# A change to a kernel

A Trainium2 kernel in raw Bass. Each change is traced through the code before it is run; then its result is given, and at the end why.

## The inputs

From the reference program:

~~~python
D_MODEL = 1024
BATCH = 1
SEQ = 512
DEPTH = 1
CHUNK = 64
N_HEADS_A = 4
HEAD_DIM_A = 64
WIDTH_A = N_HEADS_A * 2 * HEAD_DIM_A
Q_BLOCK = 128
N_HEADS_B = 8
HEAD_DIM_B = 64
WIDTH_B = N_HEADS_B * HEAD_DIM_B
N_PREV_CHUNKS = 8
REL_CLIP = 128
IN_COLS = 3 * WIDTH_A + 3 * WIDTH_B + 2 * D_MODEL
N_EXPERTS = 32
TOP_K = 4
D_FF = 1024
SWIGLU_ALPHA = 1.702
SWIGLU_LIMIT = 7.0
EXPERT_BLOCK = 128
DEEPNORM_ALPHA = (2 * DEPTH) ** 0.25
DEEPNORM_BETA = (8 * DEPTH) ** -0.25
LN_EPS = 1e-5
HEAD_DIM = D_MODEL // 16
NSA_HEADS = 6
NSA_KV_GROUPS = 2
NSA_HPG = NSA_HEADS // NSA_KV_GROUPS
CMP_BLOCK = 32
CMP_STRIDE = 16
CMP_HIDDEN = 2 * HEAD_DIM
SLC_BLOCK = 64
SLC_TOPN = 16
WINDOW = 512
NSA_QBLOCK = 64
FORCE_BONUS = 1000.0
NEG_BIG = -1e30
LB_FLOOR = 1e-30
SB_HEADS = 4
SB_QBLOCK = 128
HG_HEADS = 6
HG_KDIM = HEAD_DIM
HG_VDIM = HEAD_DIM
HG_CHUNK = 64
NUM_BUCKETS = 32
MAX_DISTANCE = 128
D_NSA = NSA_HEADS * HEAD_DIM
D_KV = NSA_KV_GROUPS * HEAD_DIM
D_SB = SB_HEADS * HEAD_DIM
def setup_inputs(seed=0):
    out = dict(first_inputs(seed))
    for name, value in second_inputs(seed + 1).items():
        if name != "x":
            out[name + "_2"] = value
    return out
def setup_inputs(seed=0):
    import zlib
    import numpy as np
    out = dict(_drawn_inputs(seed))
    spreads = {}
    factors = {'b_gate': 8.0,
     'lambda_q1': 24.477,
     'lambda_k1': 3.869,
     'lambda_q2': 4.906,
     'lambda_k2': 6.718,
     'subln_w': 5.452,
     'rel_bias': 8.0,
     'w_branch_b': 3.459,
     'b_router': 8.0,
     'b_exp_in': 8.0,
     'b_exp_out': 8.0,
     'cmp_pos_2': 8.0,
     'w_ck1_2': 5.547,
     'w_ck2_2': 5.529,
     'hg_norm_w_2': 5.943,
     'rel_bias_2': 5.089,
     'ln_b_2': 2.667}
    for name, (base, spread) in spreads.items():
        noise = np.random.default_rng([zlib.crc32(name.encode()), seed]).standard_normal(out[name].shape)
        drawn = base * np.exp(spread * noise) if base else spread * noise
        out[name] = jnp.asarray(drawn.astype(out[name].dtype))
    for name, factor in factors.items():
        out[name] = (out[name] * factor).astype(out[name].dtype)
    return out
~~~

## The kernel

This version passes the check below. Parts that the changes do not touch are left out, as marked.

~~~python
import concourse.bass as bass
from concourse import mybir
from contextlib import ExitStack
F32 = mybir.dt.float32
BF16 = mybir.dt.bfloat16
F32R = mybir.dt.float32r
I32 = mybir.dt.int32
U32 = mybir.dt.uint32
ALU = mybir.AluOpType
ACT = mybir.ActivationFunctionType
AX = mybir.AxisListType
ds = bass.ds
P = 128
D = 1024
S = 512
NT = S // P
NK = D // P
NEG = -1e30
# ... lines 19 to 22 left out
HD = 64
# ... lines 24 to 30 left out
C_ID, C_GT, C_LT, C_ONE, C_IOTA, C_DIST, C_P, C_END = 0, 128, 256, 384, 512, 640, 1152, 1160
Q2, KC2, VC2, KS2, VS2, KW2, VW2, G2, Z2 = 0, 384, 512, 640, 768, 896, 1024, 1152, 1170
SBQ, SBK, SBV, SBZ = 1554, 1810, 2066, 2322
HGQ, HGF, HGI, HGZ = 2578, 2962, 3346, 3730
NSA_J = 3
N_CMP = 31
BW = 896
def column_tiles(w, first, width=P):
# ... lines 39 to 41 left out
HG_UNITS, HG_W = 3, 384
def overlaid(nc, stack, name, shape):
    whole = stack.enter_context(nc.sbuf_tensor(name, shape, F32))
# ... lines 45 to 48 left out
class Stage:
# ... lines 50 to 56 left out
    def sb(self, name, shape, dt=F32):
        return self.stack.enter_context(self.nc.sbuf_tensor(f"{self.name}_{name}", shape, dt))
    def overlaid(self, name, shape):
        return overlaid(self.nc, self.stack, f"{self.name}_{name}", shape)
    def sem(self, name):
        if self.spent is None:
            return self.stack.enter_context(self.nc.semaphore(f"{self.name}_{name}"))
        self.spent.append(self.nc.alloc_semaphore(f"{self.name}_{name}"))
        return self.spent[-1]
# ... lines 66 to 73 left out
    def counted(self, **counts):
        for name, count in counts.items():
            self.done[name] += count
# ... lines 77 to 80 left out
    def __init__(self, hi, lo, whole=None):
        self.hi, self.lo, self.whole = hi, lo, whole
    def __getitem__(self, key):
        return Split(self.hi[key], self.lo[key])
def split_product(nc, out, lhs, rhs, start, stop):
    nc.tensor.matmul(out, lhs.hi, rhs.hi, start=start, stop=False)
    nc.tensor.matmul(out, lhs.hi, rhs.lo, start=False, stop=False)
    return nc.tensor.matmul(out, lhs.lo, rhs.hi, start=False, stop=stop)
def split_lower(engine, raw, upper, lower):
    return engine.tensor_tensor(lower, raw, upper.bitcast(F32), ALU.subtract)
NORM_SEMS = ("gain_in", "shift_in", "var_ready", "std_ready", "normed", "transposed", "copied", "hi_copied")
# ... lines 92 to 118 left out
        gain_in, shift_in, var_ready, std_ready, normed, transposed, copied, hi_copied = (k.norm[x] for x in NORM_SEMS)
# ... lines 120 to 189 left out
    k.norm.counted(var_ready=1)
# ... lines 191 to 211 left out
            load_ahead(sp, k, column_tiles(A["w_in"][0], 2 * WA, 512))
# ... lines 213 to 262 left out
    b = dict(scores=st.sb("scores", [P, 4, S]), pt=st.sb("pt", [P, 3, S]), nm=st.sb("nm", [P, 4]),
             l=st.sb("l", [P, 4]), tiles_done=k.attention.done["scored"], out_done=k.attention.done["out_copied"])
    b.update((name, k.attention[name]) for name in ATTENTION_SEMS)
    return b
def attention_pe(nc, pe, k, items, b, u, between=()):
    N, between = items.n, list(between)
    per_step = -(-len(between) // (N + PV_LAG - BETWEEN_LAG))
    at = b["tiles_done"] + u * N
# ... lines 271 to 292 left out
            if it["first"] and (n == 0 or items.tiles[n - 1]["i"] != it["i"]):
# ... lines 294 to 301 left out
def attention_dve(nc, dve, k, items, b, u, copy_out):
    N = items.n
    at = b["tiles_done"] + u * N
# ... lines 305 to 322 left out
                nc.vector.scalar_tensor_tensor(out=e, in0=it["bias"](u), scalar=0.1 * NEG, in1=e,
                                               op0=ALU.is_gt, op1=ALU.mult)
# ... lines 325 to 334 left out
def attention_act(nc, act, k, items, b, u):
    N = items.n
    at = b["tiles_done"] + u * N
    for t in range(N + COPY_LAG):
        if t < N:
            s = b["scores"][:, t % 4, 0:items.tiles[t]["keys"]]
# ... lines 341 to 365 left out
UNIT_SEMS = ("w_in", "w_hi", "w_split", "projected", "evacuated", "v_hi", "v_lo", "v_ps", "v_sb", "zeroed")
def heads_stage(nc, name, k, units, load, projections, items, values, place, copy_out, keys=None):
    with Stage(nc, name) as st:
# ... lines 369 to 372 left out
        w_in, w_hi, w_split, projected, evacuated, v_hi, v_lo, v_ps, v_sb, zeroed = (k.units[x] for x in UNIT_SEMS)
# ... lines 374 to 399 left out
            def project(u, n, c):
                if c == 0:
                    pe.wait_ge(w_split, split0 + u * projections + n + 1)
                last = split_product(nc, k.bank[BANKS[n]][:, :], w[:, n, c, :], k.x_parts[:, c, :],
                                     c == 0, c == NK - 1)
                if c == NK - 1:
                    last.then_inc(projected, 1)
# ... lines 407 to 426 left out
        def _(act):
# ... lines 428 to 440 left out
            with act.Fori(0, units) as u:
                act.wait_ge(projected, projected0 + u * projections + projections)
                for m in range(2):
                    rows = slice(HD * m, HD * m + HD)
                    last = nc.scalar.activation(place["q"][m][rows, :], k.bank[BANKS[0]][rows, :], ACT.Copy,
                                                scale=HD ** -0.5)
# ... lines 447 to 451 left out
        def _(dve):
            if values is not None:
                for h in range(4):
                    dve.wait_ge(v_hi, v0 + h + 1)
                    part = slice(2 * h, 2 * h + 2)
# ... lines 457 to 471 left out
    k.attention.counted(scored=units * items.n, out_copied=units * NT)
    k.units.counted(w_in=16 * k.loads_per_unit * units, w_split=units * projections, projected=units * projections,
                    evacuated=2 * units, zeroed=1, v_hi=NT if values is not None else 0)
def first_attention_stage(nc, name, k, w, first_q, first_k, bias, shared_v, scale, out):
    with Stage(nc, name + "_heads") as st:
        q, kt = [st.sb(f"q{m}", [P, S]) for m in range(2)], st.sb("kt", [P, S])
# ... lines 478 to 480 left out
        for i in range(NT):
            for m in range(2):
                col = 0 if shared_v else HD * m
                tiles.append(dict(
                    i=i, keys=(i + 1) * P, q=q[m][:, i * P:(i + 1) * P], kt=kt[:, 0:(i + 1) * P],
                    bias=lambda u, i=i, m=m: bias(u, m, (NT - 1 - i) * P, (i + 1) * P),
                    v=lambda u, j, col=col: v[:, ds(j, 1), ds(u * P + col, width)].rearrange("p o n -> p (o n)"),
                    out=(col, width), first=m == 0 or not shared_v, last=m == 1 or not shared_v, masked=False,
                    scale=lambda u, m=m: scale(m)))
# ... lines 490 to 497 left out
def transpose_heads_stage(nc, name, k, o, o_t, heads=0, weight=None, eps=LN_EPS, factor=1.0, ahead=None):
# ... lines 499 to 501 left out
    with Stage(nc, name) as st:
        ready, transposed, sum_ready, std_ready, weight_in, weight_ready, tile_out = (
            k.heads[x] for x in HEADS_SEMS)
        parts = isinstance(o_t, Split)
# ... lines 506 to 564 left out
    k.heads.counted(transposed=tiles, ready=1 if heads else 0)
# ... lines 566 to 569 left out
def merge_stage(nc, k, A, oa_t, ob_t, m_t):
# ... lines 571 to 573 left out
    with Stage(nc, "merge") as st:
# ... lines 575 to 580 left out
        w_in = [st.sem("w0_in"), st.sem("w1_in")]
# ... lines 582 to 599 left out
        def _(pool):
            def split(p, f):
# ... lines 602 to 721 left out
    k.output.counted(w0_in=1)
# ... lines 723 to 729 left out
def route_stage(nc, k, A, r):
    with Stage(nc, "route", k.spent) as st:
# ... lines 732 to 744 left out
        before = st.sb("before", [P, MAX_BLOCKS, NE])
        slots, token, row, isnone = (st.sb(n, [P, MAX_BLOCKS]) for n in ("slots", "token", "row", "isnone"))
        token_i = st.sb("token_i", [P, MAX_BLOCKS], I32)
        w_in, logits_ps = st.sem("w_in"), st.sem("logits_ps")
        exped, chosen_ready, counted = (st.sem(n) for n in ("exped", "chosen_ready", "counted"))
# ... lines 750 to 758 left out
        def _(sp):
            sp.dma_start(wr[:, :, :], A["w_router"][0].rearrange("(k p) n -> p k n", p=P)).then_inc(w_in, 16)
            sp.dma_start(br[:, :], row_broadcast(A["b_router"][0])).then_inc(w_in, 16)
            for g in range(3):
                rows = full[32 * g:32 * g + 32, :]
# ... lines 764 to 904 left out
    k.split.counted(lo_ready=1)
def experts_stage(nc, k, A, r):
    with Stage(nc, "moe", k.spent) as st:
# ... lines 908 to 917 left out
        used, hi_ready, lo_ready = st.sem("used"), st.sem("hi_ready"), st.sem("lo_ready")
        x_ps, x_hi_ready, x_lo_ready, sel_ready = (st.sem(n) for n in ("x_ps", "x_hi_ready", "x_lo_ready", "sel_ready"))
        g_ready, sg_ready, a_ready = (st.sem(n) for n in ("g_ready", "sg_ready", "a_ready"))
# ... lines 921 to 925 left out
        def each_block(eng, body, before=None):
# ... lines 927 to 1026 left out
        def _(act):
# ... lines 1028 to 1039 left out
            def body(q, p, j):
                for h in range(HALVES):
# ... lines 1042 to 1054 left out
                    if h in (5, 9):
                        half = (5, 9).index(h)
# ... lines 1057 to 1064 left out
        def _(dve):
            def tokens_lo(j):
                for half in range(2):
                    part = slice(4 * half, 4 * half + 4)
# ... lines 1069 to 1089 left out
            def activations_lo(j, half):
                part = slice(4 * half, 4 * half + 4)
# ... lines 1092 to 1113 left out
def combine_stage(nc, k, r, x):
    with Stage(nc, "combine") as st:
        ys = [st.sb(f"ys{i}", [P, TOPK, D]) for i in range(NT - 1)]
        first_added = st.sem("first_added")
        y_in = [st.sem(f"y{i}_in") for i in range(NT)]
        rows = k.y_slots[0:SLOTS, :].rearrange("(i p c) n -> i p c n", p=P, c=TOPK)
        block = st.block()
        @block.sync
        def _(sp):
            for i in range(NT):
                if i == NT - 1:
                    sp.wait_ge(first_added, 1)
                for c in (0, 2):
                    sp.dma_start(ys[i % (NT - 1)][:, c:c + 2, :], rows[i][:, c:c + 2, :]).then_inc(y_in[i], 16)
# ... lines 1128 to 1142 left out
def nsa_keys_stage(nc, k, A, n, scratch):
    w2 = A["w_in_2"][0]
    NW = P + (Z2 - VW2)
    h0, l0, p0, w0, c0 = (k.split.done[x] for x in ("hi_ready", "lo_ready", "projected", "w_in", "copied"))
    with Stage(nc, "nsakv") as st:
# ... lines 1148 to 1161 left out
        w_in, pos_in, table_in = k.split["w_in"], st.sem("pos_in"), st.sem("table_in")
        c1_in = [st.sem("ck1_in"), st.sem("cv1_in")]
        hi_ready, lo_ready = k.split["hi_ready"], k.split["lo_ready"]
        projected, evacuated, blocks = k.split["projected"], k.split["copied"], st.sem("blocks")
        hid_ps, arg_ready, tanh_ready, hid_ready = (st.sem(x) for x in ("hid_ps", "arg_ready", "tanh_ready", "hid_ready"))
        cmp_ps, nat_ps = st.sem("cmp_ps"), st.sem("nat_ps")
        block = st.block()
        @block.sync
        def _(sp):
# ... lines 1171 to 1176 left out
            sp.wait_ge(projected, p0 + 3)
            for g in range(2):
                sp.dma_start(w1[1][HD * g:HD * g + HD, :, :],
                             A["w_cv1_2"][0].rearrange("(l d) h -> d l h", d=HD)).then_inc(c1_in[1], 16)
            sp.wait_ge(table_in, 16)
        @block.scalar
        def _(act):
# ... lines 1184 to 1187 left out
            for g in range(2):
                act.dma_start(w1[0][HD * g:HD * g + HD, :, :],
                              A["w_ck1_2"][0].rearrange("(l d) h -> d l h", d=HD)).then_inc(c1_in[0], 16)
# ... lines 1191 to 1193 left out
            for c in range(4):
                if c == 3:
                    act.wait_ge(w_in, w0 + 48)
                nc.scalar.copy(up[c][:, :, :], raws[c]).then_inc(hi_ready, 1)
            nc.scalar.copy(up_nat[:, :, :], wnat[:, :, :]).then_inc(hi_ready, 1)
            for c, dst in enumerate((src[0], src[1], n.ks_t, n.kw_t)):
                act.wait_ge(projected, p0 + c + 1)
                nc.scalar.copy(dst[:, :], k.bank[c][:, :]).then_inc(evacuated, 1)
# ... lines 1202 to 1208 left out
            nc.scalar.activation(th[:, :], t[:, :], ACT.Tanh, scale=0.7978845608028654).then_inc(tanh_ready, 1)
        @block.tensor
        def _(pe):
            for c in range(4):
                pe.wait_ge(lo_ready, l0 + c + 1)
                for f in range(NK):
                    last = split_product(nc, k.bank[c][:, :], w[c][:, f, :], k.x_parts[:, f, :], f == 0, f == NK - 1)
                last.then_inc(projected, 1)
            pe.wait_ge(lo_ready, l0 + 5)
# ... lines 1218 to 1222 left out
            pe.wait_ge(evacuated, c0 + 4)
            for c in range(2):
                pe.wait_ge(c1_in[c], (64, 32)[c])
                pe.wait_ge(blocks, c + 1)
                for g, bank in enumerate((2, 3)):
                    rows, cols = slice(HD * g, HD * g + HD), slice(c * N_CMP, (c + 1) * N_CMP)
                    for l in range(32):
                        last = nc.tensor.matmul(k.bank[bank][:, cols], w1[c][rows, l, :], blk[c][rows, l, :],
# ... lines 1231 to 1233 left out
            for g in range(2):
                nc.tensor.matmul(k.bank[0][HD * g:HD * g + HD, 0:N_CMP], wc2[0][:, :],
                                 act_h[:, g * N_CMP:(g + 1) * N_CMP], start=True, stop=True)
                last = nc.tensor.matmul(k.bank[1][0:N_CMP, HD * g:HD * g + HD],
# ... lines 1238 to 1241 left out
        def _(dve):
            for c in range(4):
                dve.wait_ge(hi_ready, h0 + c + 1)
                split_lower(nc.vector, raws[c], up[c][:, :, :], w[c].lo).then_inc(lo_ready, 1)
            dve.wait_ge(hi_ready, h0 + 5)
            split_lower(nc.vector, wnat[:, :, :], up_nat[:, :, :], w_nat.lo).then_inc(lo_ready, 1)
            dve.wait_ge(pos_in, 32)
            for c in range(2):
                dve.wait_ge(evacuated, c0 + c + 1)
                by_block = src[c][:, :].rearrange("p (n b) -> p b n", b=16)
                for a in range(2):
                    last = nc.vector.tensor_tensor(
                        blk[c][:, 16 * a:16 * a + 16, :], by_block[:, :, a:a + N_CMP],
                        pos[:, 16 * a:16 * a + 16].unsqueeze(2).to_broadcast([P, 16, N_CMP]), ALU.add)
                last.then_inc(blocks, 1)
            dve.wait_ge(hid_ps, 1)
            for g, bank in enumerate((2, 3)):
                nc.vector.tensor_copy(hid[:, :].rearrange("p (c g n) -> p c g n", c=2, g=2)[:, :, g, :],
                                      k.bank[bank][:, 0:2 * N_CMP].rearrange("p (c n) -> p c n", c=2))
            dve.drain()
            nc.vector.tensor_tensor(t[:, :], hid[:, :], hid[:, :], ALU.mult)
            dve.drain()
            nc.vector.tensor_scalar(t[:, :], t[:, :], 0.044715, 1.0, ALU.mult, ALU.add)
            dve.drain()
            nc.vector.tensor_tensor(t[:, :], t[:, :], hid[:, :], ALU.mult).then_inc(arg_ready, 1)
            dve.wait_ge(tanh_ready, 1)
            nc.vector.tensor_scalar(th[:, :], th[:, :], 1.0, 0.5, ALU.add, ALU.mult)
            dve.drain()
            nc.vector.tensor_tensor(act_h[:, :], th[:, :], hid[:, :], ALU.mult).then_inc(hid_ready, 1)
            dve.wait_ge(cmp_ps, 1)
            nc.vector.tensor_copy(n.kc_t[:, :], k.bank[0][:, 0:N_CMP])
            nc.vector.tensor_copy(n.vc[:, :], k.bank[1][0:N_CMP, 0:P])
    k.split.counted(hi_ready=5, lo_ready=5, projected=4, w_in=48, copied=4)
def nsa_attention_stage(nc, k, A, n, out):
    w2 = A["w_in_2"][0]
    with Stage(nc, "nsa_heads") as st:
        q = [st.sb(f"q{g}", [P, S]) for g in range(2)]
        tiles = []
        for i in range(NT):
            for g in range(2):
                for br in range(3):
                    keys = N_CMP if br == 0 else (i + 1) * P
                    kt = (n.kc_t, n.ks_t, n.kw_t)[br]
                    if br == 0:
                        first = BW - 481 - P * i
                        cols = slice(first, first + 16 * (N_CMP - 1) + 1, 16)
                    else:
                        cols = slice((NT - 1 - i) * P, S)
                    if br == 0:
                        def value(u, j, g=g):
                            return n.vc[0:N_CMP, HD * g:HD * g + HD]
                    else:
                        def value(u, j, g=g, v=(None, n.vs, n.vw)[br]):
                            return v[:, j, HD * g:HD * g + HD]
                    tiles.append(dict(
                        i=i, keys=keys, q=q[g][:, i * P:(i + 1) * P], kt=kt[:, 0:keys],
                        bias=lambda u, g=g, cols=cols: n.table[:, ds(u + 3 * g, 1), cols]
                            .rearrange("p o n -> p (o n)"),
                        v=value, out=(HD * g, HD), first=br == 0, last=br == 2, masked=br == 0 and i == 0,
                        scale=lambda u, i=i, c=9 * g + br: n.gates[:, i, ds(u * 3 + c, 1)]))
        out4 = out.rearrange("p i (g d) -> p i g d", g=2)
        def load(sp, u, raw):
            return [sp.dma_start(raw[:, 0, :, HD * g:HD * g + HD], column_tiles(w2, Q2 + 192 * g + u * HD, HD))
                    for g in range(2)]
        def copy_out(u, i):
            return nc.vector.tensor_copy(out4[:, i, :, ds(u * HD, HD)],
                                         k.bank[5 + i % 2][:, 0:P].rearrange("p (g d) -> p g d", g=2))
        k.loads_per_unit = 2
        heads_stage(nc, "nsa", k, NSA_J, load, 1, Items(tiles), None, dict(q=q), copy_out)
def negative_abs(nc, out, x, floor):
    return nc.vector.scalar_tensor_tensor(out=out, in0=floor, scalar=2.0, in1=x, op0=ALU.mult, op1=ALU.subtract)
# ... lines 1313 to 1336 stand in the diff
            sp.wait_ge(projected, p0 + 4)
# ... lines 1338 to 1470 stand in the diff
    with Stage(nc, "hgates") as st:
        raw_q, q_lower = st.overlaid("raw_q", [P, NK, HG_W])
        raws = [k.ahead[:, :, 0:HG_W], raw_q[:, :, :], k.ahead[:, :, 0:HG_W]]
        lowers = [k.ahead_lower[:, :, 0:HG_W], q_lower[:, :, :], k.ahead_lower[:, :, 0:HG_W]]
        up = [st.sb(f"up{x}", [P, NK, HG_W], F32R)[:, :, :] for x in "fq"]
        up.append(up[0])
        w = [Split(u, lower) for u, lower in zip(up, lowers)]
        ls, t1, t2 = h.qe, h.kd_t, h.kd
        zeros = st.sb("zeros", [P, P])
        q_in, v_in, hi_ready, lo_ready = k.split["w_in"], k.split["late_in"], k.split["hi_ready"], k.split["lo_ready"]
        arg_ready, act_done, kd_ps = (st.sem(x) for x in ("arg_ready", "act_done", "kd_ps"))
        projected, q_sb = k.split["projected"], k.split["copied"]
        edge_exp, kd_ready = st.sem("edge_exp"), st.sem("kd_ready")
        block = st.block()
        @block.sync
        def _(sp):
            sp.dma_start(raws[1], column_tiles(w2, HGQ, HG_W)).then_inc(q_in, 16)
            sp.wait_ge(projected, p0 + HG_UNITS)
            sp.dma_start(raws[2], column_tiles(w2, HGI, HG_W)).then_inc(v_in, 16)
        @block.tensor
        def _(pe):
            for n in range(2):
                pe.wait_ge(lo_ready, l0 + n + 1)
                for u in range(HG_UNITS):
                    for c in range(NK):
                        last = split_product(nc, k.bank[3 * n + u][:, :], w[n][:, c, u * P:(u + 1) * P],
                                             k.x_parts[:, c, :], c == 0, c == NK - 1)
                    last.then_inc(projected, 1)
            pe.wait_ge(lo_ready, l0 + 3)
            for i, bank in enumerate((6, 7, 3, 4)):
                if i == 2:
                    pe.wait_ge(q_sb, c0 + HG_UNITS)
                for c in range(NK):
                    last = split_product(nc, k.bank[bank][:, 0:HG_W], k.x_parts[:, c, i * P:(i + 1) * P],
                                         w[2][:, c, :], c == 0, c == NK - 1)
                last.then_inc(projected, 1)
            pe.wait_ge(kd_ready, 1)
            for u in range(HG_UNITS):
                for c in range(NT):
                    last = nc.tensor.transpose(k.bank[u][:, c * P:(c + 1) * P], h.kd[:, u, c * P:(c + 1) * P], k.ident)
                last.then_inc(kd_ps, 1)
        @block.scalar
        def _(act):
            for n, loaded in enumerate(((k.ahead_in, ahead_loads), (q_in, w0 + 16))):
                act.wait_ge(*loaded)
                nc.scalar.copy(up[n], raws[n]).then_inc(hi_ready, 1)
            act.wait_ge(arg_ready, 1)
            nc.scalar.activation(t1[:, :, :], t1[:, :, :], ACT.Exp)
            act.drain()
            nc.scalar.activation(t1[:, :, :], t1[:, :, :], ACT.Ln, bias=1.0).then_inc(act_done, 1)
            act.wait_ge(v_in, 16)
            nc.scalar.copy(up[2], raws[2]).then_inc(hi_ready, 1)
            for u in range(HG_UNITS):
                act.wait_ge(projected, p0 + HG_UNITS + u + 1)
                nc.scalar.copy(h.q[:, u, :], k.bank[3 + u][:, :]).then_inc(q_sb, 1)
            act.wait_ge(arg_ready, 2)
            nc.scalar.activation(t2[:, :, :], t2[:, :, :], ACT.Exp)
            nc.scalar.activation(h.key[:, :, :], h.key[:, :, :], ACT.Exp)
            act.drain()
            nc.scalar.activation(t2[:, :, :], t2[:, :, :], ACT.Ln, bias=1.0).then_inc(act_done, 1)
            for i, bank in enumerate((6, 7, 3, 4)):
                act.wait_ge(projected, p0 + 2 * HG_UNITS + i + 1)
                nc.scalar.copy(h.v[:, i, :], k.bank[bank][:, 0:HG_W])
            act.wait_ge(arg_ready, 3)
            nc.scalar.activation(h.kd[:, :, :], h.kd[:, :, :], ACT.Exp)
            nc.scalar.activation(h.eb[:, :, :], h.b[:, :, :], ACT.Exp).then_inc(edge_exp, 1)
            for u in range(HG_UNITS):
                act.wait_ge(kd_ps, u + 1)
                nc.scalar.copy(h.kd_t[:, u, :], k.bank[u][:, :])
        @block.vector
        def _(dve):
            nc.vector.memset(zeros[:, :], 0.0)
            def lower(n):
                dve.wait_ge(hi_ready, h0 + n + 1)
                split_lower(nc.vector, raws[n], up[n], w[n].lo).then_inc(lo_ready, 1)
            lower(0)
            lower(1)
            for u in range(HG_UNITS):
                dve.wait_ge(projected, p0 + u + 1)
                nc.vector.tensor_scalar(ls[:, u, :], k.bank[u][:, :], 0.0, None, ALU.min)
                dve.drain()
                negative_abs(nc, t1[:, u, :], k.bank[u][:, :], ls[:, u, :])
                nc.vector.tensor_tensor(h.key[:, u, :], ls[:, u, :], k.bank[u][:, :], ALU.subtract)
# ... lines 1554 to 1556 left out
            nc.vector.tensor_tensor(ls[:, :, :], ls[:, :, :], t1[:, :, :], ALU.subtract)
            nc.vector.tensor_tensor(h.key[:, :, :], h.key[:, :, :], t1[:, :, :], ALU.subtract)
# ... lines 1559 to 1579 left out
            dve.wait_ge(q_sb, c0 + HG_UNITS)
            nc.vector.tensor_tensor(h.qe[:, :, :], h.eb[:, :, :], h.q[:, :, :], ALU.mult)
    k.split.counted(hi_ready=3, lo_ready=3, projected=2 * HG_UNITS + NT, w_in=16, copied=HG_UNITS)
def hgrn_stage(nc, k, h, out):
    LEVELS = 8
    with Stage(nc, "hg") as st:
# ... lines 1586 to 1590 left out
        kd_t, qe, picked = st.sb("kd_t", [P, S]), st.sb("qe", [P, S]), st.sem("picked")
        diff_ready, lev_exp, lev_ready, lev_ps, lev_done = (st.sem(x) for x in (
            "diff_ready", "lev_exp", "lev_ready", "lev_ps", "lev_done"))
        grown, states_ready, o_ps, o_sb = (st.sem(x) for x in ("grown", "states_ready", "o_ps", "o_sb"))
        block = st.block()
        @block.gpsimd
        def _(pool):
            nc.gpsimd.memset(pool_carrier[:, :], 0.0)
            pool.drain()
            with pool.Fori(0, HG_UNITS) as u:
                pool.wait_ge(o_sb, u + 1)
# ... lines 1602 to 1606 left out
        def _(pe):
            with pe.Fori(0, HG_UNITS) as u:
                pe.wait_ge(o_sb, u + 1)
# ... lines 1610 to 1627 left out
                for c in range(NT):
                    chunk = slice(c * P, (c + 1) * P)
                    for m in range(2):
                        rows = slice(HD * m, HD * m + HD)
                        to = k.bank[5][:, c * P + HD * m:c * P + HD * m + HD]
# ... lines 1633 to 1636 left out
                last.then_inc(o_ps, 1)
        @block.scalar
        def _(act):
            with act.Fori(0, HG_UNITS) as u:
                for n in range(LEVELS - 1):
                    act.wait_ge(diff_ready, u * (LEVELS - 1) + n + 1)
                    nc.scalar.activation(lev[n % 2][:, :], lev[n % 2][:, :], ACT.Exp).then_inc(lev_exp, 1)
        @block.vector
        def _(dve):
# ... lines 1646 to 1651 left out
            dve.drain().then_inc(o_sb, 1)
            with dve.Fori(0, HG_UNITS) as u:
# ... lines 1654 to 1658 left out
                def exponents(n):
                    earlier, later = halves(unit(h.b), n)
# ... lines 1661 to 1667 left out
                def factors(n):
                    dve.wait_ge(lev_exp, u * (LEVELS - 1) + n + 1)
                    earlier, later = halves(lev[n % 2][:, :], n)
                    for m in range(2):
                        rows = slice(HD * m, HD * m + HD)
# ... lines 1673 to 1676 left out
                def itself():
                    dve.wait_ge(lev_ps, u * LEVELS + LEVELS - 2)
                    nc.vector.memset(carrier[:, :], 0.0)
                    for m in range(2):
                        rows = slice(HD * m, HD * m + HD)
# ... lines 1682 to 1695 left out
                for c in range(NT - 1):
                    for m in range(2):
                        rows = slice(HD * m, HD * m + HD)
# ... lines 1699 to 1722 left out
def silu_stage(nc, k, A, m_t):
    w2, ahead_loads = A["w_in_2"][0], k.ahead_loads
    FIRST = [Z2 + P * c for c in range(3)] + [SBZ + P * c for c in range(2)] + [HGZ + P * c for c in range(3)]
    h0, l0, p0, w0, c0 = (k.split.done[x] for x in ("hi_ready", "lo_ready", "projected", "w_in", "copied"))
    with Stage(nc, "silu") as st:
# ... lines 1728 to 1733 left out
        w_in = [k.split["w_in"], k.split["late_in"]]
        hi_ready, lo_ready = k.split["hi_ready"], k.split["lo_ready"]
        z_ps, sg_ready, gated = k.split["projected"], st.sem("sg_ready"), st.sem("gated")
# ... lines 1737 to 1784 left out
    k.split.counted(hi_ready=NK, lo_ready=NK, projected=NK, w_in=32, copied=0)
# ... lines 1786 to 1799 left out
def program(nc, A, out):
    k = Kernel()
    k.spent = []
    with ExitStack() as stack:
        def sb(name, shape, dt=F32):
            return stack.enter_context(nc.sbuf_tensor(name, shape, dt))
        k.bank = [stack.enter_context(nc.psum_tensor(f"bank{n}", [P, 512], F32)) for n in range(8)]
        k.const = sb("const", [P, C_END])
        k.hg_mask = sb("hg_mask", [P, 8 * P], I32)
        k.ident = k.const[:, C_ID:C_ID + P]
# ... lines 1810 to 1812 left out
        k.x_parts = Split(sb("x_hi", [P, NK, S], F32R)[:, :, :], sb("x_lo", [P, NK, S], F32R)[:, :, :])
        k.ahead, k.ahead_lower = overlaid(nc, stack, "ahead", [P, NK, 512])
# ... lines 1815 to 1822 left out
        k.row_stored, k.band_stored, k.t5_stored, k.mask_in, k.lam_ready = (
            stack.enter_context(nc.semaphore(n)) for n in ("row_stored", "band_stored", "t5_stored", "mask_in", "lam_ready"))
        k.band_table_in = stack.enter_context(nc.semaphore("band_table_in"))
        k.h1 = nc.dram_tensor("h1", (S, D), F32, kind="Internal").ap()
        k.y_slots = nc.dram_tensor("y_slots", (SLOTS + P, D), F32, kind="Internal").ap()
# ... lines 1828 to 1830 left out
        k.split = SharedSemaphores(nc, stack, "split", ("hi_ready", "lo_ready", "projected", "w_in", "late_in", "copied"))
# ... lines 1832 to 1834 left out
            load_merge(sp, A["w_in"][0], (A["w_branch_a"][0], A["w_branch_b"][0]), k.ahead_tiles, 0, k.ahead_in)
            k.ahead_loads += 64
        with ExitStack() as mixer:
            def msb(name, shape, dt=F32):
                return mixer.enter_context(nc.sbuf_tensor(name, shape, dt))
# ... lines 1840 to 1843 left out
                load_ahead(sp, k, column_tiles(A["w_in"][0], 5 * WA, 512))
                load_band_table(sp, k, band_table)
                spread_row(sp, k.z_t5, k.t5_row, k.t5_stored)
            with ExitStack() as s2:
                table = s2.enter_context(nc.sbuf_tensor("alibi_table", [P, 4, S], F32))
                oa = s2.enter_context(nc.sbuf_tensor("oa", [P, NT, WA], F32))
                setup_stage(nc, k, A, table)
                layer_norm_stage(nc, "ln0", k, k.x, x_t=k.x_parts, following=(A["ln1_g"][0], A["ln1_b"][0]),
                                 first=FirstNorm(nc, k, A, table))
# ... lines 1853 to 1856 left out
                transpose_heads_stage(nc, "diffnorm", k, oa[:, :, :], oa_t, 4,
                                      A["subln_w"].rearrange("o p -> p o"), LN_EPS, 1.0 - LAM_INIT,
                                      ahead=band_ahead)
# ... lines 1860 to 1872 left out
        with ExitStack() as moe:
            def rsb(name, shape, dt=F32):
                return moe.enter_context(nc.sbuf_tensor(name, shape, dt))
# ... lines 1876 to 1879 left out
            r.bias = rsb("bias", [96, 3 * FF], BF16)
# ... lines 1881 to 1887 left out
        layer_norm_stage(nc, "ln2", k, k.x, x_t=k.x_parts,
                         ahead=column_tiles(w2, KC2, 3 * P), following=(A["ln_g_2"][0], A["ln_b_2"][0]))
        with ExitStack() as mixer:
            def msb(name, shape, dt=F32):
                return mixer.enter_context(nc.sbuf_tensor(name, shape, dt))
            m_t, m_lower = overlaid(nc, mixer, "mixed_t", [P, NK, S])
            with ExitStack() as s2:
                def nsb(name, shape, dt=F32):
                    return s2.enter_context(nc.sbuf_tensor(name, shape, dt))
# ... lines 1897 to 1904 left out
                transpose_heads_stage(nc, "nsat", k, o_nsa[:, :, :], m_t[:, 0:3, :],
                                      ahead=lambda sp: load_ahead(sp, k, column_tiles(w2, SBQ, 512)))
            stick_breaking_stage(nc, k, A, m_t[:, 3:5, :])
            with ExitStack() as s2:
                def hsb(name, shape):
                    return s2.enter_context(nc.sbuf_tensor(name, shape, F32))
# ... lines 1911 to 1917 left out
                transpose_heads_stage(nc, "hgt", k, o_hg[:, :, :], m_t[:, 5:8, :], 6,
                                      A["hg_norm_w_2"][0].rearrange("(c p) -> p c", p=P), RMS_EPS,
                                      ahead=lambda sp: load_ahead(sp, k, column_tiles(w2, Z2, HG_W)))
# ... lines 1921 to 1962 left out
~~~

## The check

Each version is built for the chip and then run in the instruction-level simulator with its race detector on. The run must end, and the outputs must be finite and agree with the reference within bounds. A version can fail by a data race, a semaphore race, a deadlock, NaN or inf, wrong values, a read of memory that it has not written, or a refusal by the build. The simulator fills memory that was never written with NaN and refuses most reads of bytes that still belong to an earlier tile.

## Change 1, to the kernel above

~~~diff
--- before.py
+++ after.py
@@ -1313,24 +1313,34 @@
 def stick_breaking_stage(nc, k, A, out_t):
     w2, ahead_loads = A["w_in_2"][0], k.ahead_loads
     HEADS, WIDTHS = 4, [S - P * j for j in range(NT)]
-    AT = [sum(WIDTHS[:j]) for j in range(NT)]
-    W = sum(WIDTHS)
+    AT, W = [0, 512, 1024, 896], 1280
+    PARTS = [slice(0, 512), slice(512, 1024), slice(1024, 1280)]
+    PROJECTIONS = (0, 2, 1, 3)
     h0, l0, p0, w0, c0 = (k.split.done[x] for x in ("hi_ready", "lo_ready", "projected", "w_in", "copied"))
     with Stage(nc, "sb") as st:
         up_qk, (raw_v, v_lower) = st.sb("up_qk", [P, NK, 512], F32R), st.overlaid("raw_v", [P, NK, 256])
         up_v = st.sb("up_v", [P, NK, 256], F32R)
         w_qk, w_v = Split(up_qk[:, :, :], k.ahead_lower[:, :, :]), Split(up_v[:, :, :], v_lower[:, :, :])
-        q, kt = st.sb("q", [P, HEADS, S]), st.sb("kt", [P, 2, S])
-        v = st.sb("v", [P, NT, 256])
-        ex, ls, rest = ([st.sb(f"{x}{p}", [P, W]) for p in range(2)] for x in ("ex", "ls", "rest"))
+        qk = st.sb("qk", [P, 4, S])
+        v, beyond = st.sb("v", [P, NT, 256]), st.sb("beyond", [P, P])
+        z, t = [st.sb(f"z{s}", [P, W]) for s in range(HEADS)], [st.sb(f"t{s}", [P, W]) for s in range(HEADS + 1)]
         w_in, hi_ready, lo_ready = k.split["w_in"], k.split["hi_ready"], k.split["lo_ready"]
-        projected, q_sb, v_sb = k.split["projected"], k.split["copied"], st.sem("v_sb")
-        z_ps, z_read, log_ready, rest_ready = (st.sem(x) for x in ("z_ps", "z_read", "log_ready", "rest_ready"))
-        between, sum_ready, a_exp, a_ready, o_ps, o_sb = (st.sem(x) for x in (
-            "between", "sum_ready", "a_exp", "a_ready", "o_ps", "o_sb"))
-        zeroed = st.sem("zeroed")
+        projected, qk_sb, v_sb = k.split["projected"], k.split["copied"], st.sem("v_sb")
+        z_ps, z_copied, z_abs, z_exp, log_ready = (st.sem(x) for x in ("z_ps", "z_copied", "z_abs", "z_exp", "log_ready"))
+        shared_bank = st.sem("shared_bank")
+        rest_ready, between, sum_ready, a_exp, o_ps = (st.sem(x) for x in (
+            "rest_ready", "between", "sum_ready", "a_exp", "o_ps"))
         below = k.const[:, C_LT:C_LT + P]
         block = st.block()
+        def parts(s):
+            first = 3 * (s % 2)
+            half = 256 * (s % 2)
+            return k.bank[first][:, :], k.bank[first + 1][:, :], k.bank[2][:, half:half + 256]
+        def place(s, j):
+            whole = parts(s)
+            return (whole[0], whole[1][:, 0:384], whole[2], whole[1][:, 384:512])[j]
+        def softplus_of(s):
+            return t[s - 1] if s else t[HEADS]
         @block.sync
         def _(sp):
             sp.dma_start(raw_v[:, :, :], column_tiles(w2, SBV, 256)).then_inc(w_in, 16)
@@ -1338,133 +1348,165 @@
             load_ahead(sp, k, column_tiles(w2, HGF, HG_W))
         @block.tensor
         def _(pe):
-            for n in range(4):
-                if n % 2 == 0:
-                    pe.wait_ge(lo_ready, l0 + n // 2 + 1)
+            def project(m, bank):
+                n = PROJECTIONS[m]
+                pe.wait_ge(lo_ready, l0 + m + 1)
                 for c in range(NK):
-                    last = split_product(nc, k.bank[n][:, :], w_qk[:, c, n * P:(n + 1) * P], k.x_parts[:, c, :],
+                    last = split_product(nc, k.bank[bank][:, :], w_qk[:, c, n * P:(n + 1) * P], k.x_parts[:, c, :],
                                          c == 0, c == NK - 1)
                 last.then_inc(projected, 1)
-            pe.wait_ge(lo_ready, l0 + 3)
-            for i in range(NT):
+            def scores(pair):
+                for m, j in ((0, 2), (1, 0), (0, 0), (1, 1), (0, 1), (1, 3), (0, 3), (1, 2)):
+                    rows = slice(HD * m, HD * m + HD)
+                    if (m, j) == (1, 2):
+                        pe.wait_ge(shared_bank, pair + 1)
+                    last = nc.tensor.matmul(place(2 * pair + m, j), qk[rows, 2 + pair, j * P:(j + 1) * P],
+                                            qk[rows, pair, j * P:S], start=True, stop=True)
+                    if (m, j) == (0, 2):
+                        last.then_inc(shared_bank, 1)
+                    if (m, j) == (0, 3):
+                        last.then_inc(z_ps, 1)
+                last.then_inc(z_ps, 1)
+            def values(i, bank):
                 for c in range(NK):
-                    last = split_product(nc, k.bank[4 + i][:, 0:256], k.x_parts[:, c, i * P:(i + 1) * P],
-                                         w_v[:, c, :], c == 0, c == NK - 1)
-            last.then_inc(projected, 1)
-            def scores(s):
-                if s:
-                    pe.wait_ge(z_read, s)
+                    last = split_product(nc, k.bank[bank][:, 256 * (i % 2):256 * (i % 2) + 256],
+                                         k.x_parts[:, c, i * P:(i + 1) * P], w_v[:, c, :], c == 0, c == NK - 1)
+                if i % 2:
+                    last.then_inc(projected, 1)
+            def sum_between(s):
+                pe.wait_ge(rest_ready, s + 1)
                 for j in range(NT):
-                    last = nc.tensor.matmul(k.bank[j][:, 0:WIDTHS[j]], kt[:, s // 2, j * P:(j + 1) * P],
-                                            q[:, s, j * P:S], start=True, stop=True)
-                last.then_inc(z_ps, 1)
-            pe.wait_ge(zeroed, 1)
-            pe.wait_ge(q_sb, c0 + 4)
-            scores(0)
-            pe.wait_ge(v_sb, 1)
-            for s in range(HEADS):
-                if s + 1 < HEADS:
-                    scores(s + 1)
-                pe.wait_ge(rest_ready, s + 1)
-                if s:
-                    pe.wait_ge(o_sb, s)
-                for j in range(NT):
-                    for h in range(j, NT):
-                        later = C_GT if h == j else C_ONE
-                        last = nc.tensor.matmul(k.bank[4 + j][:, (h - j) * P:WIDTHS[j]],
-                                                k.const[:, later:later + P], rest[s % 2][:, AT[h]:AT[h] + WIDTHS[h]],
-                                                start=h == j, stop=h == NT - 1)
-                    last.then_inc(between, 1)
-                pe.wait_ge(a_ready, s + 1)
+                    to = place(s, j)
+                    nc.tensor.matmul(to[:, 0:P], k.ident, beyond[:, :], start=True, stop=False)
+                    if WIDTHS[j] > P:
+                        nc.tensor.matmul(to[:, P:WIDTHS[j]], k.const[:, C_GT:C_GT + P],
+                                         softplus_of(s)[:, AT[j] + P:AT[j] + WIDTHS[j]], start=True, stop=False)
+                    last = nc.tensor.matmul(to[:, 0:P], k.const[:, C_GT:C_GT + P],
+                                            softplus_of(s)[:, AT[j]:AT[j] + P], start=False, stop=True)
+                    for h in range(j + 1, NT):
+                        last = nc.tensor.matmul(to[:, (h - j) * P:WIDTHS[j]], k.const[:, C_ONE:C_ONE + P],
+                                                softplus_of(s)[:, AT[h]:AT[h] + WIDTHS[h]],
+                                                start=False, stop=h == NT - 1)
+                last.then_inc(between, 1)
+            def weigh(s):
+                pe.wait_ge(a_exp, s + 1)
                 rows, cols = slice(HD * (s % 2), HD * (s % 2) + HD), slice(HD * s, HD * s + HD)
                 for j in range(NT):
-                    last = nc.tensor.matmul(k.bank[4][rows, j * P:S], v[:, j, cols],
-                                            rest[s % 2][:, AT[j]:AT[j] + WIDTHS[j]], start=j == 0, stop=j == NT - 1)
+                    last = nc.tensor.matmul(k.bank[5 + s // 2][rows, j * P:S], v[:, j, cols],
+                                            z[s][:, AT[j]:AT[j] + WIDTHS[j]], start=j == 0, stop=j == NT - 1)
                 last.then_inc(o_ps, 1)
+            project(0, 5)
+            project(1, 6)
+            project(2, 7)
+            pe.wait_ge(qk_sb, c0 + 2)
+            scores(0)
+            project(3, 5)
+            pe.wait_ge(lo_ready, l0 + 5)
+            for i in range(2):
+                values(i, 6)
+            pe.wait_ge(qk_sb, c0 + 4)
+            pe.wait_ge(z_copied, 2)
+            scores(1)
+            for i in range(2, NT):
+                values(i, 7)
+            pe.wait_ge(z_copied, 4)
+            sum_between(0)
+            sum_between(1)
+            pe.wait_ge(v_sb, 2)
+            weigh(0)
+            pe.wait_ge(sum_ready, 1)
+            sum_between(2)
+            weigh(1)
+            pe.wait_ge(sum_ready, 2)
+            sum_between(3)
+            weigh(2)
+            weigh(3)
         @block.scalar
         def _(act):
+            def evacuate(m, bank):
+                n = PROJECTIONS[m]
+                act.wait_ge(projected, p0 + m + 1)
+                nc.scalar.activation(qk[:, n, :], k.bank[bank][:, :], ACT.Copy,
+                                     scale=HD ** -0.5 if n < 2 else 1.0).then_inc(qk_sb, 1)
+            def copy_scores(s):
+                act.wait_ge(z_ps, s + 1)
+                for part, bank in zip(PARTS, parts(s)):
+                    last = nc.scalar.copy(z[s][:, part], bank)
+                last.then_inc(z_copied, 1)
+            def exp(s):
+                act.wait_ge(z_abs, s + 1)
+                nc.scalar.activation(t[s][:, :], t[s][:, :], ACT.Exp, scale=-1.0).then_inc(z_exp, 1)
             act.wait_ge(k.ahead_in, ahead_loads)
-            for n in range(2):
-                nc.scalar.copy(up_qk[:, :, 256 * n:256 * n + 256], k.ahead[:, :, 256 * n:256 * n + 256])\
-                    .then_inc(hi_ready, 1)
+            for n in PROJECTIONS:
+                nc.scalar.copy(up_qk[:, :, n * P:(n + 1) * P], k.ahead[:, :, n * P:(n + 1) * P]).then_inc(hi_ready, 1)
             act.wait_ge(w_in, w0 + 16)
             nc.scalar.copy(up_v[:, :, :], raw_v[:, :, :]).then_inc(hi_ready, 1)
-            for n in range(2):
-                act.wait_ge(projected, p0 + n + 1)
-                for m in range(2):
-                    rows = slice(HD * m, HD * m + HD)
-                    last = nc.scalar.activation(q[rows, 2 * n + m, :], k.bank[n][rows, :], ACT.Copy, scale=HD ** -0.5)
-                last.then_inc(q_sb, 1)
-            for n in range(2):
-                act.wait_ge(projected, p0 + n + 3)
-                nc.scalar.copy(kt[:, n, :], k.bank[2 + n][:, :]).then_inc(q_sb, 1)
+            evacuate(0, 5)
+            evacuate(1, 6)
+            evacuate(2, 7)
+            copy_scores(0)
+            copy_scores(1)
+            evacuate(3, 5)
+            exp(0)
+            exp(1)
             act.wait_ge(projected, p0 + 5)
-            for i in range(NT):
-                last = nc.scalar.copy(v[:, i, :], k.bank[4 + i][:, 0:256])
-            last.then_inc(v_sb, 1)
-            def logs(s):
-                act.wait_ge(z_read, s + 1)
-                nc.scalar.activation(ex[s % 2][:, :], ex[s % 2][:, :], ACT.Exp)
-                act.drain()
-                nc.scalar.activation(ex[s % 2][:, :], ex[s % 2][:, :], ACT.Ln, bias=1.0).then_inc(log_ready, 1)
-            logs(0)
+            nc.scalar.copy(v[:, 0:2, :].rearrange("p i n -> p (i n)"), k.bank[6][:, :]).then_inc(v_sb, 1)
+            copy_scores(2)
+            copy_scores(3)
+            exp(2)
+            exp(3)
+            act.wait_ge(projected, p0 + 6)
+            nc.scalar.copy(v[:, 2:4, :].rearrange("p i n -> p (i n)"), k.bank[7][:, :]).then_inc(v_sb, 1)
             for s in range(HEADS):
-                if s + 1 < HEADS:
-                    logs(s + 1)
+                act.wait_ge(z_exp, s + 1)
+                nc.scalar.activation(t[s][:, :], t[s][:, :], ACT.Ln, bias=1.0).then_inc(log_ready, 1)
+            for s in range(HEADS):
                 act.wait_ge(sum_ready, s + 1)
-                nc.scalar.activation(rest[s % 2][:, :], rest[s % 2][:, :], ACT.Exp).then_inc(a_exp, 1)
+                nc.scalar.activation(z[s][:, :], z[s][:, :], ACT.Exp).then_inc(a_exp, 1)
         @block.vector
         def _(dve):
-            for n in range(2):
-                part = slice(256 * n, 256 * n + 256)
-                dve.wait_ge(hi_ready, h0 + n + 1)
+            for m, n in enumerate(PROJECTIONS):
+                part = slice(n * P, (n + 1) * P)
+                dve.wait_ge(hi_ready, h0 + m + 1)
                 split_lower(nc.vector, k.ahead[:, :, part], up_qk[:, :, part], w_qk.lo[:, :, part]).then_inc(lo_ready, 1)
-            dve.wait_ge(hi_ready, h0 + 3)
+            dve.wait_ge(hi_ready, h0 + 5)
             split_lower(nc.vector, raw_v[:, :, :], up_v[:, :, :], w_v.lo).then_inc(lo_ready, 1)
-            for s in range(HEADS):
-                m = s % 2
-                nc.vector.memset(q[HD - HD * m:P - HD * m, s, :], 0.0)
-            dve.drain().then_inc(zeroed, 1)
-            def below_zero(s):
-                dve.wait_ge(z_ps, s + 1)
-                for j in range(NT):
-                    nc.vector.tensor_scalar(ls[s % 2][:, AT[j]:AT[j] + WIDTHS[j]], k.bank[j][:, 0:WIDTHS[j]], 0.0,
-                                            None, ALU.min)
+            nc.vector.tensor_scalar(beyond[:, :], below, NEG, -NEG, ALU.mult, ALU.add)
+            def magnitudes(s):
+                dve.wait_ge(z_copied, s + 1)
+                nc.vector.scalar_tensor_tensor(out=t[s][:, :], in0=z[s][:, :], scalar=-1.0, in1=z[s][:, :],
+                                               op0=ALU.mult, op1=ALU.max).then_inc(z_abs, 1)
+            def softplus(s):
+                dve.wait_ge(log_ready, s + 1)
+                sp = softplus_of(s)
+                nc.vector.scalar_tensor_tensor(out=sp[:, :], in0=z[s][:, :], scalar=0.0, in1=t[s][:, :],
+                                               op0=ALU.max, op1=ALU.add)
+                nc.vector.scalar_tensor_tensor(out=z[s][:, :], in0=z[s][:, :], scalar=0.0, in1=t[s][:, :],
+                                               op0=ALU.min, op1=ALU.subtract)
                 dve.drain()
                 for j in range(NT):
-                    at = slice(AT[j], AT[j] + WIDTHS[j])
-                    negative_abs(nc, ex[s % 2][:, at], k.bank[j][:, 0:WIDTHS[j]], ls[s % 2][:, at])
-                    nc.vector.tensor_tensor(rest[s % 2][:, at], ls[s % 2][:, at], k.bank[j][:, 0:WIDTHS[j]],
-                                            ALU.subtract)
-                dve.drain().then_inc(z_read, 1)
-            below_zero(0)
+                    diag = sp[:, AT[j]:AT[j] + P]
+                    last = nc.vector.tensor_tensor(diag, diag, below, ALU.mult)
+                last.then_inc(rest_ready, 1)
+            def arguments(s):
+                dve.wait_ge(between, s + 1)
+                for part, bank in zip(PARTS, parts(s)):
+                    last = nc.vector.tensor_tensor(z[s][:, part], z[s][:, part], bank, ALU.subtract)
+                last.then_inc(sum_ready, 1)
             for s in range(HEADS):
-                p = s % 2
-                dve.wait_ge(log_ready, s + 1)
-                nc.vector.tensor_tensor(rest[p][:, :], rest[p][:, :], ex[p][:, :], ALU.subtract)
-                nc.vector.tensor_tensor(ls[p][:, :], ls[p][:, :], ex[p][:, :], ALU.subtract)
-                dve.drain()
-                for j in range(NT):
-                    diag = rest[p][:, AT[j]:AT[j] + P]
-                    nc.vector.tensor_tensor(diag, diag, below, ALU.mult)
-                dve.drain().then_inc(rest_ready, 1)
-                if s + 1 < HEADS:
-                    below_zero(s + 1)
-                for j in range(NT):
-                    at = slice(AT[j], AT[j] + WIDTHS[j])
-                    dve.wait_ge(between, s * 4 + NT)
-                    nc.vector.tensor_tensor(rest[p][:, at], ls[p][:, at], k.bank[4 + j][:, 0:WIDTHS[j]], ALU.add)
-                dve.drain().then_inc(sum_ready, 1)
-                dve.wait_ge(a_exp, s + 1)
-                for j in range(NT):
-                    diag = rest[p][:, AT[j]:AT[j] + P]
-                    nc.vector.tensor_tensor(diag, diag, below, ALU.mult)
-                dve.drain().then_inc(a_ready, 1)
-                dve.wait_ge(o_ps, s + 1)
-                rows = slice(HD * p, HD * p + HD)
-                nc.vector.tensor_copy(out_t[rows, s // 2, :], k.bank[4][rows, :])
-                dve.drain().then_inc(o_sb, 1)
-    k.split.counted(hi_ready=3, lo_ready=3, projected=5, w_in=16, copied=4)
+                magnitudes(s)
+            softplus(0)
+            softplus(1)
+            arguments(0)
+            softplus(2)
+            arguments(1)
+            softplus(3)
+            arguments(2)
+            arguments(3)
+            for pair in range(2):
+                dve.wait_ge(o_ps, 2 * pair + 2)
+                nc.vector.tensor_copy(out_t[:, pair, :], k.bank[5 + pair][:, :])
+    k.split.counted(hi_ready=5, lo_ready=5, projected=6, w_in=16, copied=4)
 def hgrn_gates_stage(nc, k, A, h):
     w2, ahead_loads = A["w_in_2"][0], k.ahead_loads
     h0, l0, p0, w0, c0 = (k.split.done[x] for x in ("hi_ready", "lo_ready", "projected", "w_in", "copied"))
~~~

### Trace

1. Hunks in order.
 - Layout: `AT, W = [0, 512, 1024, 896], 1280`, with `PARTS` and `PROJECTIONS = (0, 2, 1, 3)`.
 - Buffers: `q`, `kt`, `ex`, `ls` and `rest` go. `qk`, `beyond`, four `z` and five `t` arrive.
 - Semaphores: `zeroed`, `z_read`, `a_ready` and `o_sb` go. `z_copied`, `z_abs`, `z_exp` and `shared_bank` arrive.
 - `parts`/`place`: even heads use banks 0, 1 and bank 2 columns 0-255. Odd heads use banks 3, 4 and bank 2 columns 256-511.
 - PE: projections in banks 5, 6, 7; half-row `scores`; `values` in banks 6, 7; new `sum_between`; `weigh` into banks 5, 6.
 - ACT: score copies, Exp and Ln batched, v copies.
 - DVE: `beyond`, `magnitudes`, `softplus`, `arguments`; the diagonal multiply after the last Exp is gone.
 - Counts: `hi_ready=5, lo_ready=5, projected=6`.

2. Layout. Does `place` agree with `AT`? j=0 has width 512 in the first bank, at 0. j=1 has width 384 in columns 0-383 of the second, at 512. j=3 has width 128 in columns 384-511, at 896. j=2 has width 256 in the half bank, at 1024. `PARTS` maps 0-511, 512-1023 and 1024-1279 to the same three pieces, so the layouts agree.

3. Counts. ACT increments `hi_ready` four times plus one, and DVE increments `lo_ready` to match in the same order. `projected` gets four from `project` and one each after `values(1)` and `values(3)`, giving 6. `qk_sb` gets 4. The SP wait for `p0 + 4` releases `load_ahead` after all four projections, hence after every split that read `k.ahead`. The constants match.

4. Bank reuse. `project(3, 5)` and `values(0..1, 6)` follow `pe.wait_ge(qk_sb, c0 + 2)`, by which banks 5 and 6 are evacuated. `values(2..3, 7)` follow `c0 + 4`, with bank 7 read by evacuation 2. `weigh(0)` into bank 5 follows the same wait, and `weigh(2)` into bank 6 follows `v_sb` at 2. All are closed by those waits.

5. `scores`. K is 64, so m=0 and m=1 are different row tiles. Can two of them write one bank? Banks 0 and 1 take only m=0; banks 3 and 4 take only m=1. Bank 2 takes (0,2) and (1,2), and `pe.wait_ge(shared_bank, pair + 1)` stands between them, met by 1 and then 2. Between two row tiles this is ordered.

6. Is ACT ordered with that last matmul? `(0, 3)` raises `z_ps` to 1, and `copy_scores(0)` then reads bank 0, bank 1 and bank 2 columns 0-255. PE meanwhile issues (1,2) into bank 2 columns 256-511, and no semaphore orders it with the bank 2 read. The bytes are disjoint but bank and quadrants are shared. ACT first copies two 512-column banks, about a microsecond, while (1,2) follows immediately, so overlap is unlikely in time though nothing forbids it. A similar unordered pair is `arguments(0)` reading bank 2 low against `sum_between(1)` writing bank 2 high. There DVE reads bank 2 third, after 1024 elements, and PE reaches j=2 after the j=0 and j=1 matmuls. This remains a possible bank conflict, dependent on timing.

7. Deadlock. PE needs `z_copied` 2 before `scores(1)`; ACT gives it after `z_ps` 2. ACT runs `evacuate(3, 5)` after the copies, and PE issued `project(3, 5)` before that wait. `exp(0)` needs `z_abs` 1, which DVE raises from `z_copied` 1. `log_ready` leads to `rest_ready`, then `between`, then `sum_ready`. `sum_between(2)` needs `rest_ready` 3, and DVE runs `softplus(2)` right after `arguments(0)`. `weigh(1)` needs `a_exp` 2, raised after `arguments(1)`, which needs only `between` 2. No cycle appears.

8. Storage of softplus. `softplus_of(0)` is `t[4]`; `softplus_of(1)` is `t[0]`, last read by `softplus(0)` earlier on DVE with a drain between; `softplus_of(2)` is `t[1]`, likewise. PE reads `t[4]`, `t[0]`, `t[1]`, `t[2]`, none rewritten afterwards. The in-place `z` update reads its own input and follows the op that last needed the old value. The storage holds.

9. The mask. The multiply by `below` after the final Exp was removed, so masked entries now depend on `beyond`: `below * NEG + (-NEG)` is 0 where `below` is 1 and 1e30 elsewhere. `arguments` subtracts the bank from `z`, so the argument would be about -1e30 and Exp would give 0. The question is whether 1e30 survives in PSUM.

10. `sum_between(0)`, j=0, bank 0, by hand.
 - `nc.tensor.matmul(to[:, 0:P], k.ident, beyond[:, :], start=True, stop=False)` writes columns 0-127 and sets their bits.
 - The matmul into `to[:, P:WIDTHS[j]]`, also `start=True`, writes columns 128-511. The Trainium skill, PSUM — Partial Sum Buffer, states that a first matmul clears the written bits of the entire 2 KiB bank on the quadrants written, whichever columns it writes. The bits of 0-127 are now clear and the 1e30 is still there as data.
 - The diagonal matmul into `to[:, 0:P]` with `start=False` meets clear bits and overwrites. The `beyond` values are lost.
 - h=1..3 add to columns 128, 256 and 384 upward, whose bits are set; those sums are right.

11. j=1: width 384 > 128, so the same happens in bank 1 columns 0-127. j=2: width 256, the same in bank 2's half. j=3: width 128, so the second matmul is skipped and `beyond` survives in columns 384-511. Its `start=True` clears bits of finished group j=1 only, whose data stays. Every head loses the mask in three of four diagonal blocks. The other half of bank 2 is finished or not yet begun, so it is not harmed.

12. Effect. At the masked places of j=0..2, `z` holds min(z,0) minus the log term, and the bank holds a finite sum of softplus values. Exp gives a weight between 0 and 1 instead of 0. `weigh` multiplies the whole `z[s]` with `v`, so masked key positions enter the output of the first three query blocks. The values are finite, with no NaN and no unwritten read, since every column was written. For early queries few legal keys exist, so the error is large in this branch.

13. Space. Words per partition: removed 2048 + 1024 + 7680 = 10752; added 2048 + 128 + 5120 + 6400 = 13696. Growth is 2944 words, 11.5 KiB. The total cannot be formed, because the surrounding allocations are left out.

14. Weighing. The lost `beyond` is certain on every schedule under the bank-wide clear. The bank 2 pairs of step 6 are unordered but apart in likely time; a detector that judges by bank and ordering alone would report them first. Space is an unseen risk. The forecast is finite wrong values from the second `start=True` in `sum_between`, with a bank conflict as the second possibility.

Verdict before the run: it gives wrong values (chance of passing: 22 in 100).

### Result

The version failed with a data race.

~~~text
PsumBankConflict: PSUM bank conflict (core 0): Activation READ(bank2) and the earlier PE WRITE(bank2) both use PSUM bank 2, partitions 0-31, and nothing orders them: the earlier instruction is PE instruction #8151 and engine Activation is only synchronized with PE instructions through #8150.
Prior Instruction I-6801 :  PE Matmult wait:S[sb_shared_bank]>=1 out=[dt.float32@bank2_set+256:[[512, 128], [1, 256]]] in=[dt.float32@sb_qk_set+131328:[[2048, 64], [1, 256]], dt.float32@sb_qk_set+132352:[[2048, 64], [1, 128]]] start_tensor_calc=True stop_tensor_calc=True tile_size=(64, 128) tile_position=(64, 0)  update:S[sb_z_ps]++1
Current Instruction I-7049 : ACT TensorCopy out=[dt.float32@sb_z0_set+1024:[[1280, 128], [1, 256]]] in=[dt.float32@bank2_set:[[512, 128], [1, 256]]]  update:S[sb_z_copied]++1
~~~

## Trying a fix

Step 6 found this pair: PE #8151 is matmul `(1, 2)`, writing bank 2 at 256, while PE #8150, `(0, 3)`, already raised `z_ps` and frees the ACT TensorCopy of bank 2 at 0 into `sb_z0`. `(1, 2)` must precede the `(0, 3)` signal. Step 6's `arguments(0)` slip recurs for heads 1 and 2, so `sum_between(s)` must wait for `sum_ready` at j=2. The start flag of step 10 is mended too.

~~~diff
--- before.py
+++ after.py
@@ -1357,5 +1357,5 @@
                 last.then_inc(projected, 1)
             def scores(pair):
-                for m, j in ((0, 2), (1, 0), (0, 0), (1, 1), (0, 1), (1, 3), (0, 3), (1, 2)):
+                for m, j in ((0, 2), (1, 0), (0, 0), (1, 1), (0, 1), (1, 2), (0, 3), (1, 3)):
                     rows = slice(HD * m, HD * m + HD)
                     if (m, j) == (1, 2):
@@ -1378,10 +1378,9 @@
                 for j in range(NT):
                     to = place(s, j)
-                    nc.tensor.matmul(to[:, 0:P], k.ident, beyond[:, :], start=True, stop=False)
-                    if WIDTHS[j] > P:
-                        nc.tensor.matmul(to[:, P:WIDTHS[j]], k.const[:, C_GT:C_GT + P],
-                                         softplus_of(s)[:, AT[j] + P:AT[j] + WIDTHS[j]], start=True, stop=False)
-                    last = nc.tensor.matmul(to[:, 0:P], k.const[:, C_GT:C_GT + P],
-                                            softplus_of(s)[:, AT[j]:AT[j] + P], start=False, stop=True)
+                    if s and j == 2:
+                        pe.wait_ge(sum_ready, s)
+                    nc.tensor.matmul(to[:, 0:WIDTHS[j]], k.const[:, C_GT:C_GT + P],
+                                     softplus_of(s)[:, AT[j]:AT[j] + WIDTHS[j]], start=True, stop=False)
+                    last = nc.tensor.matmul(to[:, 0:P], k.ident, beyond[:, :], start=False, stop=True)
                     for h in range(j + 1, NT):
                         last = nc.tensor.matmul(to[:, (h - j) * P:WIDTHS[j]], k.const[:, C_ONE:C_ONE + P],
~~~

`z_ps` from `(0, 3)` now covers `(1, 2)`, and only bank 4 is written after it. The new waits ask for `sum_ready` 1, 2 and 3 from `arguments(0)` to `arguments(2)`, which need only earlier `between` counts, so no cycle arises. One full-width start sets every bit before `beyond` is added, so the mask survives. No count or space changes. What remains is an unseen conflict in left-out lines or a numerical surprise from 1e30. Chance of passing: 84 in 100.

The patched version stopped with an error in the simulator.

~~~text
RuntimeError: I-6939: start=False matmul into bank0 outside an open accumulation group in that PSUM bank (none started, already stopped, or the data belongs to another group): missing start=True?
~~~

### A second try, on top of the first

The run ended at a build of the sums the first try had just rewritten, and the bank 2 race was not reported again. The patch fell short: its cause for the race stands, but it kept `stop=True` on the 128-column matmul. In bank 0, j=0 opens the group with the full-width `start=True`; the `beyond` matmul then stops it, and h=1 follows with `start=False`. That is likely I-6939, for the message lists "already stopped" among its cases. The previous version stopped a group only at `h == NT - 1`, though its matmuls covered shrinking columns, so the group goes by bank and one stop ends it. The repair must leave the group open until the last h; for j=3 no h follows, so `beyond` must stop it there. `stop=j == NT - 1` supplies both for every head.

~~~diff
--- before.py
+++ after.py
@@ -1382,5 +1382,5 @@
                     nc.tensor.matmul(to[:, 0:WIDTHS[j]], k.const[:, C_GT:C_GT + P],
                                      softplus_of(s)[:, AT[j]:AT[j] + WIDTHS[j]], start=True, stop=False)
-                    last = nc.tensor.matmul(to[:, 0:P], k.ident, beyond[:, :], start=False, stop=True)
+                    last = nc.tensor.matmul(to[:, 0:P], k.ident, beyond[:, :], start=False, stop=j == NT - 1)
                     for h in range(j + 1, NT):
                         last = nc.tensor.matmul(to[:, (h - j) * P:WIDTHS[j]], k.const[:, C_ONE:C_ONE + P],
~~~

Each j now has one start, on its first matmul, and one stop, on its last: h=3 for j=0 to 2 and `beyond` for j=3. That is the old kernel's pattern with one added matmul inside the group. Flags alone change, so semaphores, counts and space stay as they were. The remaining risk is a later conflict or wrong value that neither run reached, as the simulator stopped early in the sums. Chance of passing: 87 in 100.

The patched version passed the check.

The run confirms that the three hunks together pass; none was tested alone, nor was the patched version run on a chip. It cures the race by order and keeps bank 2 shared. `sum_between(1)` to `sum_between(3)` give up overlap: j=2 waits for the previous head's `arguments`. The second cause's "at a build" is false: the simulator raised the error. "Need only earlier `between` counts" is false: `arguments(2)` also follows `softplus(3)`, which waits for `log_ready` 4.

## Why change 1 failed

The deciding rule is stated by the first message and by the Trainium skill, PSUM — Partial Sum Buffer: two engines are kept apart by bank × quadrant, so disjoint columns do not help. Before the change each head's `z_ps` came from its last score matmul, and PE waited for `z_read` before the next head's scores. Its sums used banks 4 to 7, and `o_sb` held the next head's back.

The second fault lies in the accumulation group. In this kernel, as the message puts it, the simulator refuses a `start=False` matmul outside an open accumulation group in that PSUM bank, here one already stopped. The failing version's diagonal matmul carried `stop=True` with the h matmuls still to come, and the first try kept that flag on `beyond`. One start on a group's first matmul and one stop on its last satisfy the rule.

On a chip the collision needs the two accesses to overlap in time. ACT copies two 512-column banks first, so overlap seems unlikely, but nothing forbids it. Harm is unclear and not run.

The trace in hindsight. Step 6 found the exact pair and then discounted it: "so overlap is unlikely in time though nothing forbids it". Step 14 ranked it second as "unordered but apart in likely time". The check has a race detector, and it was already visible that `copy_scores(0)` waits only for `z_ps` 1, which PE raises before (1,2); the increment on (1,2) itself brings the count to 2. This pair also comes before every `sum_between` in program order.

Step 6 was incomplete too. `arguments(1)` reads bank 2's upper half while `sum_between(2)`, held by `sum_ready` 1 and `rest_ready` 3, both raised before `arguments(1)` runs, may write its lower half. `arguments(2)` against `sum_between(3)` is alike, and `copy_scores(2)` meets pair 1's (1,2) unordered. No run reported these; the patched version orders them all. Step 7's "needs only `between` 2" leaves out that `arguments(1)` follows `softplus(2)`, which waits for `log_ready` 3; no cycle comes of it.

Steps 10 to 12 reason soundly from the bank-wide clear, but no run showed the lost mask. They passed over the early `stop=True`. The patched version has neither: one `start=True` matmul covers all of `to`, then `beyond` is added with `start=False`, and the group stops at its last matmul.

To carry over. When a change packs two results into column halves of one PSUM bank, check that every write to one half is ordered before or after each other engine's access to the other half in the same quadrants. An unordered pair should be judged by bank and quadrant, not by columns or likely timing.
